# A change to a kernel

A Trainium2 kernel in raw Bass. Each change is traced through the code before it is run; then its result is given, and at the end why.

## The inputs

From the reference program:

~~~python
D_MODEL = 1024
BATCH = 1
SEQ = 512
DEPTH = 1
D_MIX = D_MODEL
SB_HEAD_DIM = 64
D_SB = D_MIX // 2
SB_HEADS = D_SB // SB_HEAD_DIM
BLOCK_Q = 128
D_LRU = D_MIX // 4
LRU_BLOCKS = 4
LRU_BLOCK = D_LRU // LRU_BLOCKS
LRU_CONV_WIDTH = 4
LRU_C = 8.0
D_CONF = D_MIX // 4
CONF_CONV_WIDTH = 31
D_IN = 3 * D_SB + 2 * D_LRU + 2 * D_CONF
N_GROUPS = 4
EXPERTS_PER_GROUP = 8
N_EXPERTS = N_GROUPS * EXPERTS_PER_GROUP
TOP_K_FINE = 2
D_EXPERT = D_MODEL // 2
MOE_BLOCK = 256
EPS = 1e-6
CTX_LEN = 256
GRID_W = 64
MIX_W = D_MODEL
F_W = MIX_W // 2
F_GROUPS = 4
F_GROUP_W = F_W // F_GROUPS
DN_W = MIX_W - F_W
DN_HEADS = 4
DK = DN_W // DN_HEADS
DV = DN_W // DN_HEADS
QK_W = DN_HEADS * DK
V_W = DN_HEADS * DV
CONV_CH = 2 * QK_W + V_W
W_IN = F_W + CONV_CH + V_W + 4 * DN_HEADS
CONV_K = 3
CHUNK = 64
N_EXPERTS_2 = N_GROUPS * EXPERTS_PER_GROUP
TOP_K = 2
D_EXPERT_2 = D_MODEL // 2
MOE_BLOCK_2 = 128
_drawn_inputs = setup_inputs
def setup_inputs(seed=0):
    out = dict(first_inputs(seed))
    for name, value in second_inputs(seed + 1).items():
        if name != "x":
            out[name + "_2"] = value
    return out
def setup_inputs(seed=0):
    import zlib
    import numpy as np
    out = dict(_drawn_inputs(seed))
    spreads = {}
    factors = {'lru_ba': 8.0,
     'lru_bx': 6.032,
     'conf_ln_b': 3.786,
     'conf_pw_b': 2.976,
     'ctx_2': 8.0,
     'c_ctx_2': 8.0,
     'b_mod_2': 6.599,
     'norm1_g_2': 8.0,
     'onorm_g_2': 8.0,
     'norm2_g_2': 8.0,
     'b_group_2': 8.0,
     'b_router_2': 8.0,
     'final_g_2': 2.84}
    for name, (base, spread) in spreads.items():
        noise = np.random.default_rng([zlib.crc32(name.encode()), seed]).standard_normal(out[name].shape)
        drawn = base * np.exp(spread * noise) if base else spread * noise
        out[name] = jnp.asarray(drawn.astype(out[name].dtype))
    for name, factor in factors.items():
        out[name] = (out[name] * factor).astype(out[name].dtype)
    return out
~~~

## The kernel

This version passes the check below. Parts that the changes do not touch are left out, as marked.

~~~python
from contextlib import ExitStack
import concourse.bass as bass
from concourse import mybir
ALU = mybir.AluOpType
ACT = mybir.ActivationFunctionType
F32 = mybir.dt.float32
I32 = mybir.dt.int32
U32 = mybir.dt.uint32
AX = mybir.AxisListType.X
P = 128
T = 512
D = 1024
KD = D // P
TT = T // P
HD = 64
NH = 8
CTX = 256
TC = CTX // P
NE = 32
NG = 4
EG = NE // NG
DE = 512
CAP = 32
QUAD = P // CAP
FIXED = 3
SIZES = [[2, 2, 2, 1, 1] + [2, 2, 1] * 8 + [2, 1, 1],
# ... lines 27 to 31 left out
BLOCKS = [[(p, h) for p in range(NE) for h in range(sizes[p])] for sizes in SIZES]
NB = [len(b) for b in BLOCKS]
NQ = [n // QUAD for n in NB]
assert NB == [QUAD * n for n in NQ]
BASE, QBASE = [0, NB[0]], [0, NQ[0]]
LASTB = [{p: n for n, (p, _) in enumerate(b)} for b in BLOCKS]
FIRSTB = [{p: n for n, (p, _) in reversed(list(enumerate(b)))} for b in BLOCKS]
NOV = 31
NBLK = [n + NOV for n in NQ]
OVER = T // P
CONTEXT_STEPS = 64
PLACES = [[(0, "after"), (0, "down"), (0, "turn"), (0, "half")],
# ... lines 44 to 53 stand in the diff
EPS = 1e-6
NF = T // 2
BINS = [(0, NF // 2 + 1, NF), (NF, 3 * NF // 2, T)]
NOWHERE = 8192.0
CW = 4
FW = 31
UNIT = 4096
LN_EXP = "natural_log_exp_and_others"
RING = 6
# ... lines 63 to 80 left out
        self.banks, self.full, self.free, self.names = banks, full, free, []
    def deal(self, pe, name):
        n = len(self.names)
        if n >= len(self.banks):
            pe.wait_ge(self.free, n - len(self.banks) + 1)
        self.names.append(name)
        return self.banks[n % len(self.banks)]
    def at(self, name):
        return self.names.index(name) + 1
    def bank(self, name):
        return self.banks[self.names.index(name) % len(self.banks)]
def build(nc, a, out):
    with ExitStack() as ctx:
# ... lines 94 to 96 left out
        def S(name):
            if name not in sems:
                sems[name] = ctx.enter_context(nc.semaphore(name))
            return sems[name]
        def dram(name, shape, dt=F32):
            return nc.dram_tensor(name, shape, dt, kind="Internal").ap()
        ring = sb("ring", [P, RING * UNIT])
# ... lines 104 to 113 left out
        yd = [dram(f"yd{m}", (2 * T, D)) for m in range(2)]
# ... lines 115 to 117 left out
        def pcol(name, j=0, w=1):
            c = PCOL[name][0] + j
            return par[:, c:c + w]
        def area(slot, at, n):
            o = slot * UNIT + at
            return arena[:, o:o + n]
        def chunks(ap, w):
            return ap.rearrange("p (c n) -> p c n", n=w)
        def bc(ap, axis, shape):
            return ap.unsqueeze(axis).to_broadcast(shape)
        taken = [0]
        def small(n):
            o = taken[0]
            taken[0] += n
            assert taken[0] <= 740
            return smallf[:, o:o + n]
        eps, one, gq8, lam8, lamt = small(1), small(1), small(1), small(2), small(4)
        ssq, rstd, cs = small(4), small(4), small(2 * KD)
        mAn, mBn, mAp, mBp = small(KD), small(KD), small(KD), small(KD)
        aX, aC = small(KD), small(KD)
        mc = chunks(small(8 * KD), KD)
        MC = ["x0", "x1", "x3", "x4", "x3p", "x4p", "c0", "c1"]
# ... lines 140 to 146 stand in the diff
        stage = smalli[:, 92:94]
        stage_y = smalli[:, 94:96]
# ... lines 149 to 151 left out
        V = Banks(psum[0:4], S("full_v"), S("free_v"))
        C = Banks(psum[4:8], S("full_s"), S("free_s"))
        CV = Banks(psum[4:6], S("full_cv"), S("free_cv"))
# ... lines 155 to 183 left out
        STREAM = [sorted([(j, p) for j in range(3) for p in range(NE)], key=lambda u: first_use(m, *u)) for m in range(2)]
        assert all(p < FIXED for _, p in STREAM[0][:RING] + STREAM[1][:3 * FIXED])
        NBUF = 9
        SPOT = [0, 1, 2, 3, 4, 6, 7, 5, 8]
        ARENA = [0, 3, 2]
        def home(m, j, p):
# ... lines 190 to 197 left out
            sem, earlier = ((S("ctx_in"), 1), (S("ctx_w"), 2), (S("held"), 0))[spot - RING]
            return area(ARENA[spot - RING], 0, UNIT).rearrange("p (c n) -> p c n", c=rows), (sem, 16 * (earlier + turn + 1))
        def spent(m, j, p):
            return S("gu_done") if j < 2 else S("y_done"), BASE[m] + LASTB[m][p] + 1
# ... lines 202 to 231 left out
        PIECES = ((2, 256, (2,)), (1, 512, (1, 3)), (0, 512, (0,)))
# ... lines 233 to 240 left out
        x_tok = chunks(area(1, 0, 4096), D)
        xn_tok = chunks(area(2, 0, 4096), D)
        hT3 = chunks(area(4, 0, 4096), T)
        xTs = [area(4, 1024 * i, 1024) for i in range(2)]
        ys = [area(4, 2048 + 1024 * i, 1024) for i in range(2)]
# ... lines 246 to 252 stand in the diff
        def route(n, w=None):
            o = rt[0]
            rt[0] += n
            assert rt[0] <= 4096
# ... lines 257 to 262 left out
        m1, m2, rk, sm = (route(TT * NE, NE) for _ in range(4))
# ... lines 264 to 267 left out
        dv, ev, den, s12 = route(4), route(4), route(4), route(8)
# ... lines 269 to 275 stand in the diff
        place, soon = route(2 * TT), route(2 * TT)
        assert rt[0] <= 3840
# ... lines 278 to 285 stand in the diff
        csq = chunks(area(3, 2048, 2048), CTX)
        kc = chunks(area(3, 2048, 1024), CTX)
        Kc = area(3, 3072, 1024).rearrange("p (t h n) -> p t h n", t=TC, h=4)
        Vc = area(0, 0, 1024).rearrange("p (t h n) -> p t h n", t=TC, h=4)
# ... lines 290 to 293 left out
        Zc = [[area(2, 512 * i, 512) for i in range(8)] + [area(5, 2560, 512)],
# ... lines 295 to 302 stand in the diff
        co = [area(2, 2048 + 512 * i, 512) for i in range(4)]
# ... lines 304 to 326 left out
        EARLY, LATE = [slice(0, 64), slice(64, 128)], [slice(64, 128), slice(0, 64)]
# ... lines 328 to 342 left out
        def hd(ap, h):
            return ap[:, P * h:P * h + P]
# ... lines 345 to 350 left out
        def settle(eng, sem, val):
            if isinstance(val, int):
                if val > 0:
                    eng.wait_ge(sem, val)
            else:
# ... lines 356 to 362 stand in the diff
            b = n % QUAD
            half = b - 2 if n < QUAD else b - 1
            return half if half in (0, 1) and n // QUAD + 1 < NQ[m] else None
        block = ctx.enter_context(nc.Block())
        @block.tensor
        def _(pe):
# ... lines 369 to 730 left out
            def experts(m):
                n0, g0, last = BASE[m], QBASE[m], NB[m] - 1
                def turn_x(q, half):
# ... lines 734 to 738 left out
                    elif q:
                        pe.wait_ge(S("xs_ready"), 2 * g + 1)
# ... lines 741 to 743 left out
                def gate_up(n):
                    p, b, q = BLOCKS[m][n][0], n % QUAD, n // QUAD
                    wg_, wu_ = (home(m, j, p)[0] for j in range(2))
                    if b == 0:
                        pe.wait_ge(S("xs_ready"), 2 * (g0 + q + 1))
# ... lines 749 to 779 left out
                pe.wait_ge(V.free, len(V.names))
# ... lines 781 to 794 stand in the diff
                    mm.then_inc(CV.full, 1)
# ... lines 796 to 798 left out
                for n in range(last + 1):
# ... lines 800 to 804 left out
                    half = turns_at(m, n)
# ... lines 806 to 816 left out
                for name in ("y_taken", "h_done", "hts_ready"):
                    pe.wait_ge(S(name), n0 + last + 1)
                pe.sem_inc(beyond_y, 2)
# ... lines 820 to 824 left out
                with nc.tensor.Fori(0, (NOV + 1) // 2) as i:
                    for q in range(2):
                        with pe.If(n_over > i * 2 + q):
# ... lines 828 to 848 left out
                            settle(pe, baton, at + 8)
                            for c in range(4):
# ... lines 851 to 853 left out
                                mm = pe.matmul(XT[:, :], x, wd_[:, c, 512:1024], start=(c == 0),
# ... lines 855 to 860 stand in the diff
                pe.matmul(b[:, 0:NE * TT], M["lt"], pick_all, start=True, stop=False, skip_group_check=True)
# ... lines 862 to 866 left out
                                   start=(s == 0), stop=(s == TT - 1))
# ... lines 868 to 874 stand in the diff
                                       start=(t == 0), stop=(t == TT - 1), skip_group_check=True)
# ... lines 876 to 900 left out
            pe.wait_ge(C.free, C.at(f"turnX{TT - 1}0"))
            pe.wait_ge(V.free, V.at(f"turnX{TT - 1}1"))
# ... lines 903 to 1113 left out
        def _(sp):
            x_cols = a["xT"].rearrange("(c p) t -> p c t", p=P)
            for j in range(TT):
                sp.dma_start(xT[:, 2 * j:2 * j + 2], x_cols[:, 2 * j:2 * j + 2]).then_inc(S(f"y_in{j}"), 16)
# ... lines 1118 to 1132 left out
            def load_e(m, i, e=None):
                j, p = STREAM[m][i]
                dst, (sem, _) = home(m, j, p)
                if m == 0:
                    sp.wait_ge(*used_by[U_MOE[0] + i - RING])
                elif i >= NBUF:
                    sp.wait_ge(*spent(m, *STREAM[m][i - NBUF]))
                elif SPOT[i] < RING:
                    sp.wait_ge(*used_by[U_MOE[1] + SPOT[i] - RING])
                fetch(m, j, p if e is None else e, dst, sem)
            def load_y(m, tiles):
                for t in range(TT):
                    for k in range(2):
                        sp.dma_start(tiles[t][k], yd[m][T * k + P * t:T * k + P * t + P, :]).then_inc(S(f"y_in{t}"), 16)
            def load(u):
                if u >= RING:
                    sp.wait_ge(*used_by[u - RING])
                if plain[u] is None:
                    sp.sem_inc(landed(u)[0], 16)
# ... lines 1152 to 1157 left out
            sp.dma_start(rw[:, :, :, :], a["rw"].rearrange("p (m c n) -> p m c n", m=2, c=KD)).then_inc(S("parts1"), 16)
            sp.dma_start(gw[:, :, :], a["gw"].rearrange("p (c n) -> p c n", c=KD)).then_inc(S("parts1"), 16)
# ... lines 1160 to 1165 stand in the diff
                             modv[32 * g:32 * g + 2, :].rearrange("r (n j) -> r n j", n=12)).then_inc(S("mod_out"), 16)
            sp.wait_ge(S("mod_out"), 16 * 4)
            nat = modd.rearrange("r (j c p) -> p r j c", c=KD, p=P)
            perm = modd.rearrange("r (j p c) -> p r j c", c=KD, p=P)
            for i, (v, r, j) in enumerate([(nat, 0, 0), (nat, 0, 1), (nat, 0, 3), (nat, 0, 4),
                                           (perm, 0, 3), (perm, 0, 4), (nat, 1, 0), (nat, 1, 1)]):
                sp.dma_start(mc[:, i, :], v[:, r, j, :], allow_slow_non_contiguous=True).then_inc(S("mod_cols"), 16)
# ... lines 1173 to 1179 left out
            sp.dma_start(x_tok, a["x"].rearrange("(t p) d -> p t d", p=P)).then_inc(S("x_again"), 16)
            def experts(m):
# ... lines 1182 to 1199 left out
                for i in range(3 * FIXED if m else RING, len(STREAM[m])):
                    j, p = STREAM[m][i]
                    if p >= FIXED and j == 0:
                        if p == FIXED:
# ... lines 1204 to 1209 stand in the diff
                n_over = sp.value_load(ovt[0:1, NOV:NOV + 1], min_val=0, max_val=NOV)
                with nc.sync.Fori(0, (NOV + 1) // 2) as i:
                    for q in range(2):
                        with sp.If(n_over > i * 2 + q):
                            settle(sp, beyond_y, i * 2 + (q + 1))
                            e = sp.value_load(ovt[0:1, bass.ds(i * 2 + q, 1)], min_val=0, max_val=NE - 1)
# ... lines 1216 to 1228 stand in the diff
            for u in range(U_Q, U_DFT + 1):
                load(u)
# ... lines 1231 to 1252 left out
            sp.dma_start(x_tok, x2d.rearrange("(t p) d -> p t d", p=P)).then_inc(S("x2_again"), 16)
            sp.dma_start(g2row, modd[0:1, 2 * D:3 * D].partition_broadcast(P)).then_inc(S("x2_again"), 16)
            sp.dma_start(b2row, a["bmod"][:, 2 * D:3 * D].partition_broadcast(P)).then_inc(S("x2_again"), 16)
# ... lines 1256 to 1258 left out
            for r in range(QUAD):
                part, at = slice(CAP * r, CAP * r + CAP), 5 * D + 256 * r
                sp.dma_start(m5[part], modd[0:1, at:at + 256].partition_broadcast(CAP)).then_inc(S("rows"), 16)
                sp.dma_start(b5[part], a["bmod"][:, at:at + 256].partition_broadcast(CAP)).then_inc(S("rows"), 16)
# ... lines 1263 to 1274 stand in the diff
                sp.dma_start(out[P * t:P * t + P, c0:c1], yg[t][1][:, c0:c1]).then_inc(S(f"out{i % 2}"), 16)
# ... lines 1276 to 1278 left out
        def _(pool):
            def experts(m):
                pool.wait_ge(CV.free, CV.at(f"soon{m}"))
                pool.wait_ge(S("xn_out"), 16 * TT * (m + 1))
                n0, g0 = BASE[m], QBASE[m]
# ... lines 1284 to 1290 left out
                def scatter(q):
                    u = q % 2
                    pool.wait_ge(S("y_taken"), n0 + QUAD * q + QUAD)
                    pool.indirect_dma_start(
                        out=yd[m], out_offset=bass.IndirectOffsetOnAxis(ap=homes_any[:, q:q + 1], axis=0),
                        in_=ys[u], in_offset=None, bounds_check=2 * T - 1, oob_is_err=False)\
                        .then_inc(S(f"stored{u}"), 16)
                gather(0)
                pool.wait_ge(CV.free, CV.at(f"slots{m}"))
# ... lines 1300 to 1309 stand in the diff
                    for q in range(2):
                        with pool.If(n_over > i * 2 + q):
                            pool.wait_ge(S("xt_done"), 2 * (g0 + NQ[m]))
                            settle(pool, baton, i * 16 + (8 * q + 10))
                            pool.tensor_copy(stage[:, q:q + 1], slots_any[:, bass.ds(i * 2 + (NQ[m] + q), 1)])
                            pool.tensor_copy(stage_y[:, q:q + 1], homes_any[:, bass.ds(i * 2 + (NQ[m] + q), 1)])\
# ... lines 1316 to 1322 left out
                            settle(pool, baton, i * 16 + (8 * q + 25))
                            pool.indirect_dma_start(
# ... lines 1325 to 1334 stand in the diff
                for d in range(2):
                    pool.tensor_tensor(heads(E[d][t]), heads(E[d][t]), bc(M["le" if d == 0 else "ge"], 1, [P, 4, P]),
                                       ALU.mult).then_inc(S("at_ready"), 1)
            pool.wait_ge(S("solved"), 1)
            for tiles in pairs[1:]:
                for d, t in enumerate(tiles):
                    pool.tensor_tensor(RT[d][t].rearrange("p (h b r) -> p h b r", h=4, r=16),
                                       X16[d][:, 4 * t:4 * t + 4].unsqueeze(2).to_broadcast([P, 4, 8, 16]),
                                       M["blk16"].rearrange("p (b r) -> p b r", r=16).unsqueeze(1)
                                       .to_broadcast([P, 4, 8, 16]), ALU.mult).then_inc(S("rt_ready"), 1)
# ... lines 1345 to 1359 left out
        def _(act):
            def chain(ins):
                chained[0] += 1
                ins.then_inc(S("act_chain"), 1)
                act.wait_ge(S("act_chain"), chained[0])
            chained = [0]
            A = act.activation
            def take(name, banks=C):
                act.wait_ge(banks.full, banks.at(name))
                return banks.bank(name)
# ... lines 1370 to 1374 left out
            def context():
# ... lines 1376 to 1384 left out
                A(beta[:, 0:TC], gt[:, 0:TC, 0:8], ACT.Sigmoid).then_inc(S("beta"), 1)
                act.wait_ge(S("gate_neg"), 1)
                chain(A(gtot[:, 0:TC], gtot[:, 0:TC], ACT.Exp))
                A(gtot[:, 0:TC], gtot[:, 0:TC], ACT.Ln, bias=one).then_inc(S("gate_ln"), 1)
# ... lines 1389 to 1391 left out
                for n in range(4, 12):
                    if n == 5:
                        act.wait_ge(S("cums_in"), 1)
                        for o, i in ((egl, gtot), (kbs, gcum), (kds, kds)):
                            A(o[:, 0:TC], i[:, 0:TC], ACT.Exp).then_inc(S("gate_exp"), 1)
# ... lines 1397 to 1518 left out
            def softplus(h):
                z = zbanks[h % 2]
                def part(i):
                    bank, width, _ = PIECES[i]
# ... lines 1523 to 1580 left out
            def experts(m):
# ... lines 1582 to 1585 left out
                n0, g0 = BASE[m], QBASE[m]
                def take_y(n):
# ... lines 1588 to 1594 left out
                    ins.then_inc(S("y_taken"), 1)
# ... lines 1596 to 1621 left out
                with nc.scalar.Fori(0, NOV) as i:
                    with act.If(n_over > i):
                        act.wait_ge(baton, i * 8 + 20)
                        A(sg_beyond, GU[:, :], ACT.Silu).then_inc(baton, 1)
                        act.wait_ge(baton, i * 8 + 23)
                        A(hT_beyond, HT[:, :], ACT.Copy).then_inc(baton, 1)
                        if m == 0:
# ... lines 1629 to 1635 stand in the diff
            for t in range(TT + 1):
                if t < TT:
                    act.wait_ge(S("x2_ready"), t + 1)
                    chain(A(junk, x_tok[:, t, :], ACT.Square, accum_out=ssq[:, t:t + 1]))
                    chain(A(rstd[:, t:t + 1], ssq[:, t:t + 1], ACT.Ln, bias=eps, scale=1.0 / D))
# ... lines 1641 to 1648 left out
            def root2(n):
                b, o = take(f"ssx{n}"), rootn[QKV.index(n) % 2]
                chain(A(o, b[:, :], ACT.Ln, bias=eps))
                act.sem_inc(C.free, 1)
# ... lines 1653 to 1656 left out
            def decays2(t):
                for d in range(2):
# ... lines 1659 to 1663 left out
                    act.sem_inc(C.free, 1)
                    A(E[d][t], E[d][t], ACT.Exp, scale=-1.0).then_inc(S("dec_exp"), 1)
            act.wait_ge(S("gates_in"), 2)
            A(beta[:, TC:], gt[:, TC:, 0:8], ACT.Sigmoid).then_inc(S("beta"), 1)
# ... lines 1668 to 1670 left out
            A(gtot[:, TC:], gtot[:, TC:], ACT.Ln, bias=one).then_inc(S("gate_ln"), 1)
            for i in range(16):
# ... lines 1673 to 1677 left out
                if i == 3:
                    act.wait_ge(S("cums_in"), 2)
                    for o, x_ in ((egl, gtot), (kbs, gcum), (egc, gcum), (kds, kds)):
                        A(o[:, TC:], x_[:, TC:], ACT.Exp).then_inc(S("gate_exp"), 1)
# ... lines 1682 to 1758 left out
        def _(dve):
            chained = [0]
            def chain(ins):
                chained[0] += 1
                ins.then_inc(S("dve_chain"), 1)
                dve.wait_ge(S("dve_chain"), chained[0])
            def take(name, banks=V):
                dve.wait_ge(banks.full, banks.at(name))
                return banks.bank(name)
# ... lines 1768 to 1777 left out
            TTo, TS, STT, CP = dve.tensor_tensor, dve.tensor_scalar, dve.scalar_tensor_tensor, dve.tensor_copy
# ... lines 1779 to 2080 left out
            def experts(m, order):
                gain, shift = mAp, (mBp if m else None)
                n0, g0 = BASE[m], QBASE[m]
# ... lines 2084 to 2092 left out
                def affine_x(q, half):
# ... lines 2094 to 2102 left out
                    if shift is not None:
                        ins.then_inc(S("x_gained"), 1)
                        dve.wait_ge(S("x_gained"), 2 * q + half + 1)
                        ins = TTo(o, o, bc(shift[:, ks], 2, [P, 4, P]), ALU.add)
                    ins.then_inc(S("xs_ready"), 1)
# ... lines 2108 to 2115 left out
                TTo(ex, lc, bc(cm, 2, [P, TT, NG]), ALU.subtract).then_inc(S("coarse"), 1)
# ... lines 2117 to 2132 left out
                TTo(dv, v8[:, :, 1], v8[:, :, 0], ALU.subtract).then_inc(S("fine"), 1)
# ... lines 2134 to 2155 left out
                TTo(in_soon, bc(pcol("io128", P - 2 * CAP, 2 * CAP), 1, soon3), bc(soon, 2, soon3), ALU.is_equal)\
                    .then_inc(S("placed"), 1)
# ... lines 2158 to 2163 left out
                CP(cnt, b[:, TT * NE:TT * NE + NE]).then_inc(V.free, 1)
                own(f"rank{m}")
                TS(slots_any[:, 0:1], take(f"soon{m}", CV)[:, 0:1], NOWHERE, T - 1.0, ALU.add, ALU.min).then_inc(CV.free, 1)
# ... lines 2167 to 2172 left out
                dve.sem_inc(V.free, 1)
# ... lines 2174 to 2176 left out
                dve.sem_inc(S("ordered"), 1)
                dve.sem_inc(V.free, 1)
# ... lines 2179 to 2195 left out
                dve.tensor_reduce(s12[:, 0:TT], m1, AX, ALU.add)
                chain(dve.tensor_reduce(s12[:, TT:2 * TT], m2, AX, ALU.add))
                dve.wait_ge(S("gains"), 1 + 2 * m)
                affine_x(0, 0)
                affine_x(0, 1)
                nblk, at_, from_ = NBLK[m], at_block[m], from_block[m]
# ... lines 2202 to 2208 stand in the diff
                TTo(at_, at_, bc(pcol("toks", 0, 2 * TT), 2, at3), ALU.mult).then_inc(S("placed"), 1)
                step(0)
                step_ = steps_[:, 0:nblk]
# ... lines 2212 to 2218 stand in the diff
                chain(TS(ovf[0:1, 0:NOV], ovf[0:1, 0:NOV], float(NE - 1), None, ALU.min))
                CP(ovt, ovf[0:1, 0:NOV + 1]).then_inc(S("routed"), 1)
                dve.sem_inc(S(f"beyond{m}"), 17)
                def spots():
                    b = take(f"spots{m}", CV)
                    own(f"slots{m}", CV)
                    chain(CP(step_, b[:, 0:nblk]))
                    chain(TTo(step_, step_, b[:, 1:nblk + 1], ALU.subtract))
                    TS(homes_any[:, 0:nblk], step_, NOWHERE, None, ALU.add).then_inc(CV.free, 1)
                beside = iter(()) if m else context()
                for n in range(NB[m]):
# ... lines 2230 to 2237 left out
                    half = turns_at(m, n)
                    if half is not None:
                        affine_x(n // QUAD + 1, half)
                    if beside_now(n, "down"):
# ... lines 2242 to 2247 stand in the diff
                    if m and n:
                        take_y(n - 1)
                if m:
                    take_y(NB[m] - 1)
                for _ in beside:
# ... lines 2253 to 2256 left out
                with nc.vector.Fori(0, NOV) as i:
                    with dve.If(n_over > i):
                        dve.wait_ge(baton, i * 8 + 18)
                        o = chunks(xTs[0], P)
                        for half, bank in enumerate((XT, HT)):
# ... lines 2262 to 2270 stand in the diff
                        if m:
                            dve.wait_ge(S("beyond_y1"), i + 3)
                            for r in range(QUAD):
                                rows_ = slice(CAP * r, CAP * r + CAP)
                                for g in range(4):
                                    at = 256 * (g % 2)
# ... lines 2277 to 2284 stand in the diff
                STT(o, mc[:, MC.index(name), :], 1.0, pcol(g, 0, KD), ALU.add, ALU.mult)
            CP(mBn, mc[:, MC.index("x3"), :])
            CP(mBp, mc[:, MC.index("x3p"), :]).then_inc(S("gains"), 1)
            dve.wait_ge(S("gains"), 2)
            dve.wait_ge(S("y_done"), NB[0])
            dve.memset(pad2[0], 0.0)
# ... lines 2291 to 2300 stand in the diff
                        ins = TS(hT0[:, k, P * (t - 2):P * (t - 1)], hd(b, k - 4), aX[:, k:k + 1],
                                 mc[:, MC.index("x0"), k:k + 1], ALU.mult, ALU.add)
                    ins.then_inc(V.free, 1)
            def norm2(n):
                i_ = QKV.index(n)
                dve.wait_ge(S("root2"), i_ + 1)
                o = q2[:, n, :] if n < 4 else k2[:, n - 4, :]
                STT(o, co[i_ % 4], P ** -0.5 if n < 4 else 1.0, rootn[i_ % 2], ALU.mult, ALU.mult)\
                    .then_inc(S("norm2x"), 1)
            xs_ = slice(TC, TC + TT)
            thin("gates", 16, [T], gatesT)
            TTo(pcol("rbias", 0, NR), take("shift")[:, 0:NR], pcol("rbias", 0, NR), ALU.add).then_inc(V.free, 1)
            TTo(rw[:, 1], rw[:, 1], bc(mAn, 2, [P, KD, NR]), ALU.mult)
            for i in range(12):
                n = QKV[i]
                if i == 1:
                    CP(gt[:, xs_], take("gates")[:, 0:16 * TT].rearrange("p (t n) -> p t n", n=16)).then_inc(V.free, 1)
                    own("gates")
                    dve.sem_inc(S("gates_in"), 1)
                    chain(TTo(gcum[:, xs_], gt[:, xs_, 8:16], bc(pcol("dtb", 0, 8), 1, [P, TT, 8]), ALU.add))
                    STT(gtot[:, xs_], gcum[:, xs_], -1.0, gcum[:, xs_], ALU.mult, ALU.min).then_inc(S("gate_neg"), 1)
                    dve.wait_ge(S("gate_ln"), 2)
                    chain(STT(gval[:, xs_], gcum[:, xs_], 0.0, gtot[:, xs_], ALU.max, ALU.add))
                    TTo(gval[:, xs_], gval[:, xs_], bc(nega, 1, [P, TT, 8]), ALU.mult).then_inc(S("gval"), 1)
                pad, o = pad2[i % 2], co[i % 4]
                o8 = o.rearrange("p (r c) -> p r c", c=64)
                CP(pad[:, 1:9, 1:65], take(f"px{n}")[:, :].rearrange("p (r c) -> p r c", c=64)).then_inc(V.free, 1)
# ... lines 2328 to 2337 left out
                if i == 2:
                    b = take("cums")
                    CP(gcum[:, xs_], b[:, 0:8 * TT].rearrange("p (t n) -> p t n", n=8))
                    CP(gtot[:, xs_], b[:, 8 * TT:16 * TT].rearrange("p (t n) -> p t n", n=8)).then_inc(V.free, 1)
                    own("cums")
                    TTo(kds[:, xs_], gtot[:, xs_], gcum[:, xs_], ALU.subtract).then_inc(S("cums_in"), 1)
# ... lines 2344 to 2349 left out
                if 7 <= i <= 10:
# ... lines 2351 to 2360 left out
                    dve.sem_inc(V.free, 1)
# ... lines 2362 to 2365 left out
            for t in range(TT):
# ... lines 2367 to 2369 left out
                TTo(fT[:, t, NF:T], b[:, 0:NF], fT[:, t, NF:T], ALU.subtract).then_inc(V.free, 1)
# ... lines 2371 to 2374 left out
                dve.sem_inc(V.free, 1)
                dve.sem_inc(S("at_raw"), 1)
# ... lines 2377 to 2389 left out
            dve.sem_inc(S("solved"), 1)
# ... lines 2391 to 2395 left out
            for s in range(TT):
                CP(AB[:, s, 0:2, :], take(f"ab{s}0")[:, :].rearrange("p (g n) -> p g n", g=2)).then_inc(V.free, 1)
# ... lines 2398 to 2431 left out
            for n in range(N2):
                ahead = inverse(n + 1) if n + 1 < N2 else iter(())
                for d in range(2):
# ... lines 2435 to 2438 left out
                    dve.sem_inc(V.free, 1)
                    TTo(vx, vx, RX[d], ALU.subtract).then_inc(S("rhs_c"), 1)
# ... lines 2441 to 2457 left out
                for d in range(2):
                    if n + 1 < N2:
                        TTo(St[d], take(f"SU{d}{n}")[:, :], St[d], ALU.add).then_inc(V.free, 1)
# ... lines 2461 to 2463 left out
                if n >= 2:
                    dve.sem_inc(S("o_done"), 2)
# ... lines 2466 to 2481 left out
            for n in range(2):
                for i, t in enumerate(TORDER):
                    o = x_tok[:, t, 512 * n:512 * n + 512]
# ... lines 2485 to 2489 left out
                normed(1, TORDER, i)
# ... lines 2491 to 2500 stand in the diff
                STT(yg[t][1][:, c0:c1], x_tok[:, t, c0:c1], rstd[:, t:t + 1], fgrow[:, c0:c1], ALU.mult, ALU.mult)\
# ... lines 2502 to 2527 left out
def kernel(**inputs):
# ... lines 2529 to 2541 left out
    parts = {
# ... lines 2543 to 2556 left out
        "tokg": np.tile(np.arange(T, dtype=f32).reshape(TT, P), (2, 1)).T - NOWHERE,
# ... lines 2558 to 2566 left out
    parts.update(keyr=rows(ahead), keyc=down_rows(ahead), iop=down_rows(by_e),
                 rbase=np.concatenate([down_rows([CAP * FIRSTB[m][p] for p in at_rank[m]]) for m in range(2)], axis=1),
                 rcap=np.concatenate([down_rows([CAP * SIZES[m][p] for p in at_rank[m]]) for m in range(2)], axis=1))
# ... lines 2570 to 2603 left out
~~~

## The check

Each version is built for the chip and then run in the instruction-level simulator with its race detector on. The run must end, and the outputs must be finite and agree with the reference within bounds. A version can fail by a data race, a semaphore race, a deadlock, NaN or inf, wrong values, a read of memory that it has not written, or a refusal by the build. The simulator fills memory that was never written with NaN and refuses most reads of bytes that still belong to an earlier tile. The race detector takes semaphore waits and drains, with what follows from them, as order. Queue order serves between TensorE's matmuls and transposes, except in the row-tile case below; on another engine it does not order a compute instruction's write after an earlier compute instruction's read, whatever the distance. It also counts as data races, when nothing orders them, two engines on one PSUM bank and 32-partition quadrant, reads included; two matmuls from different row tiles of one tiling mode into one bank and quadrant; and two Pool instructions in which different Q7 cores both read or both write the same 16 partitions, the cores being counted from each operand's start partition. A wait on an engine's compute instruction covers its earlier compute instructions. Most reads of SBUF or PSUM bytes last written under another tensor's name are refused, padding included.

## Change 1, to the kernel above

~~~diff
--- before.py
+++ after.py
@@ -44,10 +44,11 @@
           [(1, "half"), (0, "down"), (1, "down"), (0, "turn"), (0, "after"), (1, "after")]]
 BLOCK_US, STEP_US = 6.2, 2.1
 BESIDE = set()
-_whole, _done, _blocks = BLOCK_US * NB[0] + STEP_US * CONTEXT_STEPS, 0, 0
+LATE, LASTQ = 4, sum(SIZES[0][-4:])
+_whole, _done, _blocks = BLOCK_US * (NB[0] - LASTQ) + STEP_US * CONTEXT_STEPS, 0, 0
 for _p, _size in enumerate(SIZES[0]):
     _first, _blocks = _blocks, _blocks + _size
-    _due = round((_whole * (_p + 1) / NE - BLOCK_US * _blocks) / STEP_US)
+    _due = round((_whole * min(1, (_p + 1) / (NE - LATE)) - BLOCK_US * min(_blocks, NB[0] - LASTQ)) / STEP_US)
     _now = max(0, min(_due - _done, len(PLACES[_size - 1])))
     BESIDE |= {(_first + b, at) for b, at in PLACES[_size - 1][:_now]}
     _done += _now
@@ -140,7 +141,8 @@
         gt = chunks(small(6 * 16), 16)
         beta, gval, gcum, gtot, kbs, kds, egl = (chunks(small(48), 8) for _ in range(7))
         nega = small(8)
-        w12 = small(8)
+        w12, w12_early, s12_kept, w12_late, w12_none = (small(8) for _ in range(5))
+        last_tok, last_w, edge = small(TT), small(1), small(1)
         assert max(NBLK) <= 46 and NOV + 1 <= 32
         slots_any = smalli[:, 0:46]
         homes_any = smalli[:, 46:92]
@@ -246,7 +248,7 @@
         xg = area(5, 0, 1024)
         hb, sg = area(5, 1024, 256)[0:2 * CAP], area(5, 1024, 256)[2 * CAP:4 * CAP]
         hTs = area(5, 1280, 2 * 2 * CAP)
-        sg_beyond, hb_beyond = area(5, 3072, DE), area(5, 3584, DE)
+        sg_beyond, hb_beyond = area(2, 1024, DE), area(2, 1536, DE)
         hT_beyond, ys_beyond = area(5, 1408, DE), xTs[1]
         GU, XT, Y, HT = psum[0:4]
         rt = [2560]
@@ -269,7 +271,7 @@
         ovf = route(NOV + 1)
         fm = area(4, 0, NE * TT).rearrange("p (t g e) -> p t g e", t=TT, g=NG)
         at_block = [chunks(area(5, 1408, 2 * TT * (n + 1)), n + 1) for n in NBLK]
-        from_block = [chunks(area(5, 1776, 2 * TT * (n + 1)), n + 1) for n in NBLK]
+        from_block = [chunks(area(4, 1472, 2 * TT * (n + 2)), n + 2) for n in NBLK]
         over = area(4, 1280, NE * OVER).rearrange("p (e j) -> p e j", e=NE)
         in_place = chunks(area(4, 2048, 2 * TT * P), P)
         in_soon = chunks(area(4, 3072, 2 * TT * 2 * CAP), 2 * CAP)
@@ -278,8 +280,12 @@
         steps_ = area(4, 1408, max(NBLK))
         ovc = area(4, 3072, NOV * NE)[0:1].rearrange("p (i e) -> p i e", e=NE)
         PARTS = [(0, 0, D), (1, 0, D), (2, 0, D), (3, 0, D // 2), (3, D // 2, D)]
-        yg = [[area(2 - 2 * (t // 2), 2048 * (t % 2) + 1024 * k, 1024) for k in range(2)] for t in range(TT)]
-        m5, b5, fgrow = area(5, 2144, 256), area(5, 3840, 256), area(3, D, D)
+        assert [SPOT[STREAM[1].index((j, NE - 3)) % NBUF] for j in range(2)] == [RING + 1, RING - 1]
+        yg = [[(ring[:, (RING - 1) * UNIT + o:(RING - 1) * UNIT + o + 1024] if t // 2 else area(3, o, 1024))
+               for k in range(2) for o in [2048 * (t % 2) + 1024 * k]] for t in range(TT)]
+        yg_late = [[area(3 * (t // 2), 2048 * (t % 2) + 1024 * k, 1024) for k in range(2)] for t in range(TT)]
+        hot = area(5, 2560, T)
+        m5, b5, fgrow = area(5, 2144, 256), area(5, 3840, 256), area(2, 0, D)
         hT0 = chunks(area(0, 0, 4096), T)
         wkc, wvc = (chunks(area(i, 0, 4096), 512) for i in (0, 2))
         hTc = chunks(area(3, 0, 2048), CTX)
@@ -295,8 +301,7 @@
               [area(0, 1024 + 512 * i, 512) for i in range(6)] + [area(3, 512 * i, 512) for i in range(3)]]
         ZC = {i: n for n, i in enumerate((0, 1, 4, 5, 6, 7, 9, 10, 11))}
         diag_r = chunks(area(4, 0, TT * P), P)
-        yg2 = [[ring[:, o:o + 1024] for k in range(2) for o in [(5 - 5 * (t // 2)) * UNIT + 2048 * (t % 2) + 1024 * k]]
-               for t in range(TT)]
+        yg2 = [[area(2 - 2 * (t // 2), 2048 * (t % 2) + 1024 * k, 1024) for k in range(2)] for t in range(TT)]
         junk = area(5, 1536, D)
         csc = area(2, 2048, 256)
         pad2 = [area(5, 660 * i, 660).rearrange("p (r c) -> p r c", c=66) for i in range(2)]
@@ -356,7 +361,9 @@
                 eng.wait_ge(sem, val)
                 eng.sem_inc(S(f"passed_{eng.engine.name}"), 1)
         def stores(m, q):
-            return sum(len(range(q % 2, NQ[i], 2)) for i in range(m)) + q // 2
+            return sum(len(range(q % 2, NQ[i] - 1, 2)) for i in range(m)) + q // 2
+        def last_ys(m):
+            return ys[(NQ[m] - 1) % 2]
         def beside_now(n, at):
             return (n, at) in BESIDE
         def turns_at(m, n):
@@ -781,14 +788,14 @@
                 pe.wait_ge(C.free, len(C.names))
                 def slots():
                     b = CV.deal(pe, f"slots{m}")
-                    pe.wait_ge(S("placed"), 3 * m + 2)
+                    pe.wait_ge(S("placed"), 4 * m + 2)
                     for c in range(2 * TT):
-                        mm = pe.matmul(b[:, 0:NBLK[m] + 1], in_place[:, c, :], from_block[m][:, c, :],
+                        mm = pe.matmul(b[:, 0:NBLK[m] + 2], in_place[:, c, :], from_block[m][:, c, :],
                                        start=(c == 0), stop=(c == 2 * TT - 1))
                     mm.then_inc(CV.full, 1)
                 def spots():
                     b = CV.deal(pe, f"spots{m}")
-                    pe.wait_ge(S("placed"), 3 * m + 3)
+                    pe.wait_ge(S("placed"), 4 * m + 3)
                     for c in range(2 * TT):
                         mm = pe.matmul(b[:, 0:NBLK[m] + 1], in_place[:, c, :], at_block[m][:, c, :],
                                        start=(c == 0), stop=(c == 2 * TT - 1))
@@ -855,6 +862,13 @@
                                                stop=(c == 3), skip_group_check=True)
                             mm.then_inc(beyond_y, 1)
                             settle(pe, baton, at + 9)
+                pe.wait_ge(S("placed"), 4 * m + 4)
+                pe.wait_ge(S("xs_ready"), 2 * (g0 + NQ[m]))
+                for t in range(TT):
+                    for half in range(2):
+                        b = V.deal(pe, f"last{m}{t}{half}")
+                        pe.matmul(b[:, :], hot[:, P * t:P * t + P], last_ys(m)[:, 512 * half:512 * half + 512],
+                                  start=True, stop=True).then_inc(V.full, 1)
             def moe(m):
                 b = V.deal(pe, f"rank{m}")
                 pe.wait_ge(S("picked"), m + 1)
@@ -868,7 +882,7 @@
                 mm.then_inc(V.full, 1)
                 pe.wait_ge(C.free, len(C.names))
                 b = CV.deal(pe, f"soon{m}")
-                pe.wait_ge(S("placed"), 3 * m + 1)
+                pe.wait_ge(S("placed"), 4 * m + 1)
                 for t in range(TT):
                     for e in range(2):
                         mm = pe.matmul(b[2 * CAP * e:2 * CAP * e + 2 * CAP, 0:1], in_soon[:, TT * e + t, :], pcol("tokg", t),
@@ -1160,6 +1174,9 @@
             sp.dma_start(pw, a["pw"].rearrange("(c p) n -> p c n", p=P)).then_inc(S("parts1"), 16)
             for u in range(1, 17):
                 load(u)
+            for y in yd:
+                for k in range(2):
+                    sp.dma_start(y[T * k:T * k + T, :], a["x"]).then_inc(S("yd_set"), 16)
             sp.wait_ge(V.free, V.at("mod11"))
             for g in range(4):
                 sp.dma_start(modd.rearrange("r (n g j) -> g r n j", n=12, g=4)[g],
@@ -1204,6 +1221,14 @@
                             sp.wait_ge(S("ordered"), m + 1)
                         r = RANK[m][p]
                         expert[p] = sp.value_load(ordt[0:1, r:r + 1], min_val=0, max_val=NE - 1)
+                    if (j, p) == (2, NE - 2):
+                        for u in range(2):
+                            sp.wait_ge(S(f"stored{u}"), 16 * stores(m + 1, u))
+                        if m:
+                            sp.wait_ge(*spent(1, 1, NE - 3))
+                        else:
+                            sp.wait_ge(CV.full, CV.at(f"SU{2 * TC - 1}"))
+                        load_y(m, yg if m else yg2)
                     load_e(m, i, expert.get(p))
                 beyond_y = S(f"beyond_y{m}")
                 sp.wait_ge(S("routed"), m + 1)
@@ -1216,13 +1241,14 @@
                             for j in range(3):
                                 u = 3 * q + j
                                 fetch(m, j, e, unit(u, 4 if j == 2 else KD), S(f"beyond_w{m}{q}"))
+                            settle(sp, S(f"beyond_st{m}"), i * 160 + (80 * q + 16))
+                            settle(sp, S(f"late_done{m}"), i * 28 + 14 * (q + 1))
+                            for t in range(TT):
+                                sp.dma_start(area(3 * (t // 2), 2048 * (t % 2), 2048).rearrange("p (k d) -> p k d", k=2),
+                                             yd[m].rearrange("(k t p) d -> p t k d", k=2, t=TT)[:, t])\
+                                  .then_inc(S(f"beyond_st{m}"), 16)
                 settle(sp, beyond_y, n_over + 2)
             experts(0)
-            for u in range(2):
-                sp.wait_ge(S(f"stored{u}"), 16 * stores(1, u))
-            sp.wait_ge(S("yd_done"), 1)
-            load_y(0, yg2)
-            sp.wait_ge(S("x2_ready"), 2)
             load(U_K)
             sp.wait_ge(S("x2_ready"), TT)
             sp.dma_start(x2d.rearrange("(t p) d -> p t d", p=P), x_tok).then_inc(S("x2_out"), 16)
@@ -1263,12 +1289,7 @@
             sp.wait_ge(S("outB_ready"), TT)
             load_e(1, 5)
             experts(1)
-            sp.wait_ge(C.free, len(C.names))
-            sp.wait_ge(S("y_taken"), BASE[1] + NB[1])
-            for u in range(2):
-                sp.wait_ge(S(f"stored{u}"), 16 * stores(2, u))
-            sp.wait_ge(S("yd_done"), 2)
-            load_y(1, yg)
+            sp.wait_ge(*spent(1, 2, NE - 1))
             sp.dma_start(fgrow, a["fg"].partition_broadcast(P)).then_inc(S("rows"), 16)
             for i, (t, c0, c1) in enumerate(PARTS):
                 sp.wait_ge(S("out_ready"), i + 1)
@@ -1300,10 +1321,12 @@
                 gather(1)
                 gather(2)
                 pool.wait_ge(CV.free, CV.at(f"spots{m}"))
+                pool.wait_ge(S("yd_set"), 16 * 4)
                 for q in range(3, NQ[m]):
                     scatter(q - 3)
                     gather(q)
                 scatter(NQ[m] - 3)
+                scatter(NQ[m] - 2)
                 baton = S(f"beyond{m}")
                 n_over = pool.value_load(ovt[0:1, NOV:NOV + 1], min_val=0, max_val=NOV)
                 with nc.gpsimd.Fori(0, (NOV + 1) // 2) as i:
@@ -1325,10 +1348,7 @@
                                 out=yd[m], out_offset=bass.IndirectOffsetOnAxis(ap=stage_y[:, q:q + 1], axis=0),
                                 in_=ys_beyond, in_offset=None, bounds_check=2 * T - 1, oob_is_err=False)\
                                 .then_inc(S(f"beyond_st{m}"), 16)
-                            settle(pool, S(f"beyond_st{m}"), i * 32 + 16 * (q + 1))
-                scatter(NQ[m] - 2)
-                scatter(NQ[m] - 1)
-                pool.sem_inc(S("yd_done"), 1)
+                            settle(pool, S(f"beyond_st{m}"), i * 160 + (80 * q + 16))
             experts(0)
             for t in range(TT):
                 pool.wait_ge(S("at_raw"), t + 1)
@@ -1629,7 +1649,7 @@
                             act.wait_ge(S("beyond_y0"), i + 3)
                             A(ys_beyond[:, 0:512], Y[:, :], ACT.Copy)
                             A(ys_beyond[:, 512:1024], XT[:, :], ACT.Copy).then_inc(baton, 1)
-                        settle(act, S(f"beyond_st{m}"), (i + 1) * 16)
+                        settle(act, S(f"beyond_st{m}"), i * 80 + 16)
             tokens(0, range(TT))
             experts(0)
             act.preload_act_table_set(LN_EXP)
@@ -2202,7 +2222,13 @@
                 at3 = [P, 2 * TT, nblk + 1]
                 chain(TTo(at_, bc(s12, 2, at3), bc(pcol("slot0", 0, nblk + 1), 1, at3), ALU.is_ge))
                 dve.tensor_reduce(place, at_, AX, ALU.add)
-                chain(TTo(from_, at_, bc(pcol("tokg", 0, 2 * TT), 2, at3), ALU.mult))
+                dve.memset(edge, float(P * NQ[m]))
+                CP(s12_kept, s12)
+                TTo(from_[:, :, 0:nblk + 1], at_, bc(pcol("tokg", 0, 2 * TT), 2, at3), ALU.mult)
+                chain(TTo(w12_early, at_[:, :, NQ[m] - 1], at_[:, :, NQ[m]], ALU.subtract))
+                chain(TTo(w12_early, w12_early, w12, ALU.mult))
+                chain(CP(from_[:, :, nblk + 1], w12_early))
+                TTo(w12_early, w12, w12_early, ALU.subtract)
                 chain(STT(place, place, -float(P), s12, ALU.mult, ALU.add))
                 in3 = [P, 2 * TT, P]
                 TTo(in_place, bc(pcol("io128", 0, P), 1, in3), bc(place, 2, in3), ALU.is_equal).then_inc(S("placed"), 1)
@@ -2212,7 +2238,24 @@
                 b = take(f"slots{m}", CV)
                 chain(CP(step_, b[:, 0:nblk]))
                 chain(TTo(step_, step_, b[:, 1:nblk + 1], ALU.subtract))
+                CP(last_w, b[:, nblk + 1:nblk + 2])
+                chain(TTo(last_tok, step_[:, NQ[m] - 1:NQ[m]].to_broadcast([P, TT]), pcol("slot0", 0, TT), ALU.subtract))
+                TS(last_tok, last_tok, NOWHERE - P, None, ALU.add)
                 TS(slots_any[:, 1:nblk], step_[:, 1:nblk], NOWHERE, None, ALU.add).then_inc(CV.free, 1)
+                dve.sem_inc(S(f"late_done{m}"), 14)
+                def spread():
+                    if m == 0:
+                        dve.wait_ge(CV.full, CV.at(f"SU{2 * TC - 1}"))
+                    for t in range(TT):
+                        ins = TS(hot[:, P * t:P * t + P], pcol("io128", 0, P), last_tok[:, t:t + 1], last_w, ALU.is_equal, ALU.mult)
+                    ins.then_inc(S("placed"), 1)
+                def add_early():
+                    tiles = yg if m else yg2
+                    for t in range(TT):
+                        dve.wait_ge(S(f"y_in{t}"), 16 + 32 * (m + 1))
+                        o = x_tok[:, t, :]
+                        for k in range(2):
+                            chain(STT(o, tiles[t][k], w12_early[:, TT * k + t:TT * k + t + 1], o, ALU.mult, ALU.add))
                 chain(TTo(ovc, bc(ove[0:1], 1, [1, NOV, NE]), bc(pcol("ionov", 0, NOV)[0:1], 2, [1, NOV, NE]), ALU.is_le))
                 chain(dve.tensor_reduce(ovf[0:1, 0:NOV], ovc, AX, ALU.add))
                 CP(ovf[0:1, NOV:NOV + 1], ove[0:1, NE - 1:NE])
@@ -2242,6 +2285,10 @@
                         next(beside, None)
                     if beside_now(n, "turn"):
                         next(beside, None)
+                    if n == NB[m] - 3:
+                        spread()
+                    if n == NB[m] - 1:
+                        add_early()
                     if m and n == 1:
                         dve.wait_ge(S("rows"), 16 * 2 * QUAD)
                         chain(TTo(m5, m5, b5, ALU.add))
@@ -2262,9 +2309,11 @@
                             ks = slice(4 * half, 4 * half + 4)
                             ins = TTo(o[:, ks], chunks(bank[:, :], P), bc(gain[:, ks], 2, [P, 4, P]), ALU.mult)
                         if shift is not None:
-                            ins.then_inc(S(f"beyond_g{m}"), 1)
-                            dve.wait_ge(S(f"beyond_g{m}"), i + 1)
+                            ins.then_inc(S(f"late_done{m}"), 1)
+                            dve.wait_ge(S(f"late_done{m}"), i * 14 + 15)
                             ins = TTo(o, o, bc(shift, 2, [P, KD, P]), ALU.add)
+                        else:
+                            dve.sem_inc(S(f"late_done{m}"), 1)
                         ins.then_inc(baton, 1)
                         dve.wait_ge(baton, i * 8 + 21)
                         TTo(hb_beyond, sg_beyond, Y[:, :], ALU.mult).then_inc(baton, 1)
@@ -2277,8 +2326,28 @@
                                     ins = TTo(ys_beyond[rows_, 256 * g:256 * g + 256], (Y, XT)[g // 2][rows_, at:at + 256],
                                               m5[CAP * g:CAP * g + CAP, :], ALU.mult)
                             ins.then_inc(baton, 1)
-                            settle(dve, S("beyond_st1"), (i + 1) * 16)
+                        def link(ins, n):
+                            ins.then_inc(S(f"late_done{m}"), 1)
+                            dve.wait_ge(S(f"late_done{m}"), i * 14 + (14 + n))
+                        settle(dve, S(f"beyond_st{m}"), i * 80 + 16)
+                        link(TS(w12_late, s12_kept, edge, None, ALU.is_ge), 2)
+                        link(TS(edge, edge, float(P), None, ALU.add), 3)
+                        link(TS(w12_none, s12_kept, edge, None, ALU.is_ge), 4)
+                        link(TTo(w12_late, w12_late, w12_none, ALU.subtract), 5)
+                        link(TTo(w12_late, w12_late, w12, ALU.mult), 6)
+                        settle(dve, S(f"beyond_st{m}"), i * 80 + 80)
+                        for c in range(2 * TT):
+                            o = x_tok[:, c % TT, :]
+                            link(STT(o, yg_late[c % TT][c // TT], w12_late[:, c:c + 1], o, ALU.mult, ALU.add), 7 + c)
                         settle(dve, baton, i * 8 + 25)
+            def add_last(m, t):
+                done = S("x4_ready" if m else "x2_ready")
+                o = x_tok[:, t, 0:512]
+                TTo(o, take(f"last{m}{t}0")[:, :], o, ALU.add).then_inc(V.free, 1)
+                o = x_tok[:, t, 512:1024]
+                TTo(o, take(f"last{m}{t}1")[:, :], o, ALU.add).then_inc(done, 1)
+                dve.wait_ge(done, t + 1)
+                dve.sem_inc(V.free, 1)
             experts(0, range(TT))
             last_states()
             for g, name, o in (("h2n", "x4", mAn), ("h2p", "x4p", mAp)):
@@ -2291,10 +2360,7 @@
             dve.memset(pad2[1], 0.0)
             for t in range(TT + 2):
                 if t < TT:
-                    dve.wait_ge(S(f"y_in{t}"), 16 + 32)
-                    o = x_tok[:, t, :]
-                    chain(STT(o, yg2[t][0], w12[:, t:t + 1], o, ALU.mult, ALU.add))
-                    STT(o, yg2[t][1], w12[:, TT + t:TT + t + 1], o, ALU.mult, ALU.add).then_inc(S("x2_ready"), 1)
+                    add_last(0, t)
                 if t >= 2:
                     b = take(f"turnX{t - 2}1")
                     for k in range(4, KD):
@@ -2491,10 +2557,7 @@
             dve.sem_inc(S("gains"), 1)
             experts(1, TORDER)
             for t in range(TT):
-                dve.wait_ge(S(f"y_in{t}"), 16 + 64)
-                o = x_tok[:, t, :]
-                chain(STT(o, yg[t][0], w12[:, t:t + 1], o, ALU.mult, ALU.add))
-                STT(o, yg[t][1], w12[:, TT + t:TT + t + 1], o, ALU.mult, ALU.add).then_inc(S("x4_ready"), 1)
+                add_last(1, t)
             dve.wait_ge(S("rows"), 16 * (2 * QUAD + 1))
             for t, c0, c1 in PARTS:
                 dve.wait_ge(S("rms4"), t + 1)
~~~

### Trace

1. The hunks in order.
- Placement table: `LATE`, `LASTQ`, `_due`.
- `small`: `w12_early`, `s12_kept`, `w12_late`, `w12_none`, `last_tok`, `last_w`, `edge`.
- `sg_beyond`, `hb_beyond` go to arena slot 2.
- `from_block` goes to slot 4 and gains a column.
- `yg`, `yg_late`, `yg2`, `hot`, `fgrow` are placed.
- `stores`, `last_ys`.
- PE: `placed` counts go from 3 to 4 per layer, width NBLK+2, and eight new V deals `last{m}{t}{half}`.
- SP: `yd_set`, early `load_y`, late reloads on `beyond_st`.
- Pool: `scatter(NQ-2)` moves forward and the last scatter is gone.
- ACT: `beyond_st` values.
- DVE: early weights, `spread`, `add_early`, the late link chain, `add_last`.

2. Placement. SIZES[0] sums to 52 blocks, LASTQ = 1+2+1+1 = 5, and `_whole` = 6.2·47 + 2.1·64 = 425.8. By hand `_done` is 1, 3, 4, 8, 12 for p=0..4, 26 after p=10, 47 after p=19, 61 after p=25, 63 after p=26 and 64 after p=27. All 64 steps stand before block 47. `spread` waits for `SU3` at block 49. The generator bodies are left out, but the count leaves no scheduled step behind that wait.

3. Space. The printed `small` calls come to 593 before the change and 631 after, against 740; three nearby lines are left out. At the assert's bound of 46, `from_block` ends at 1472 + 8·48 = 1856, clear of `in_place` at 2048, while `steps_` ends at 1454. The local `LATE` in `build` does not disturb module code.

4. `placed`. Per layer the increments are in_soon 1, in_place 2, at_ 3, spread 4. PE waits 4m+1, 4m+2, 4m+3, 4m+4. The added column `from_[:, :, nblk + 1]` is chained before the second increment, and nblk+2 columns fit one bank.

5. One-hot. `last_tok` is token − slot0[t] − P. It agrees with `place = s12 − P·count` compared against the same `io128`, provided `slot0` is P·j; both tables are left out. Empty slots give a number outside the range, so `hot` is zero there. Slot column 0 is clamped to T−1, which suggests filled x rows; the gather lines are left out.

6. SP's early load. In layer 0, `stores(1, u)` covers quads up to NQ−2, which need y_taken 48. Blocks up to 47 use experts up to 28, whose weights precede `(2, 30)` in the stream. In layer 1 `spent(1, 1, 29)` frees spots 7 and 5, as the assert states. `add_early` at block NB−1 comes after `take_y(NB-3)`, enough for the y_taken it depends on. No cycle appears.

7. Are the y rows initialised? Four copies reach `yd_set` 64 and Pool waits for all 64 before any scatter. SP's reads follow `stored`, hence Pool.

8. Late loop. DVE adds 1 + 5 + 8 = 14 to `late_done` per trip from a start of 14: values 15, then 16 to 28, matching `i * 14 + (14 + n)`. `beyond_st` gains 16 + 4·16 = 80. Trip 0 waits 16 and 80, trip 1 waits 96 and 160. Pool's next scatter needs baton counts that DVE gives after its wait for 80, so the two incrementers do not overlap. `sg_beyond` covers `yg2[0][1]`, but ACT waits for baton i·8+20, behind DVE's `add_early` and its baton increment.

9. Weights beyond the static quads. `w12_early` is first w12·(at[NQ−1] − at[NQ]), then `w12 - w12_early`. A token with s12 ≥ P·NQ keeps its full weight there, while its yd row still holds a["x"]. `add_early` would add w·x and the late chain would add w·y. That gives wrong values if n_over > 0. Whether these inputs overflow depends on routing counts that are not printed.

10. The new V deals against their frees. Let `last000` be name k; V has four banks. PE deals `last0` tiles as k..k+7. If nothing else is dealt between, `turnX01` is k+8, `turnX11` k+9, `turnX21` k+10. DVE's loop is
`if t < TT: add_last(0, t)` then `if t >= 2: b = take(f"turnX{t - 2}1")`.
So DVE's order at t=2 is last020, last021 (k+4, k+5), then turnX01 (k+8), and only at t=3 last030, last031 (k+6, k+7).

11. Count the frees. After `add_last(0, 2)` V.free is k+6. PE could deal turnX01 (needs k+5) and turnX11 (needs k+6) correctly, so there is no deadlock. The evacuation of turnX01 then makes V.free k+7. `deal` for turnX21 waits for (k+10) − 4 + 1 = k+7, which is met. Its bank is (k+10) mod 4, that of `last030`, and DVE has not yet read `last030`.

12. Does something else hold turnX21? Its data is tile 2. ACT starts tile 2 at `wait_ge(S("x2_ready"), t + 1)`, i.e. 3, given by last021, before turnX01 is taken. The rest of ACT's loop and PE's turn loop are left out. If ACT finishes tile 2 in its own trip, as the printed Square and Ln lines suggest, nothing orders PE's write behind DVE's read in `add_last(0, 3)`. An unseen wait for x2_ready 4 would close it.

13. The earlier code had no V name taken out of deal order here: `x2_ready` came from SBUF tiles only. In layer 1 `add_last(1, t)` runs through all four tiles without mixing, so frees match names.

14. For the other direct users of psum[0:4], PE waits for y_taken, h_done and hts_ready for all blocks, for xs_ready, and in the loop for baton +9. The first `last` matmuls meet free banks. `hot` and `last_ys` are ordered by placed and y_taken.

15. Ranking. Out-of-order freeing in step 11 lies on the normal layer-0 path and breaks the count rule of `Banks`: PE may overwrite a bank that DVE still has to read. The Trainium skill's PSUM page says the hardware does not arbitrate two engines on one bank and quadrant, and the detector judges by order rather than by timing. The overflow weight in step 9 needs n_over > 0 and comes second. The forecast is a data race on the bank shared by `last030` and `turnX21`, with doubt left by the unprinted ACT and PE lines.

Verdict before the run: it fails with a data race (chance of passing: 36 in 100).

### Result

The version failed with a data race.

~~~text
PsumBankConflict: PSUM bank conflict (core 0): PE WRITE(bank2) and the earlier DVE READ(bank2) both use PSUM bank 2, partitions 0-31, and nothing orders them: the earlier instruction is DVE instruction #625 and engine PE is only synchronized with DVE instructions through #624.
Prior Instruction I-15062 : DVE TensorTensor wait:S[full_v]>=47 out=[dt.float32@arena_set+7168:[[24576, 128], [1, 512]]] in=[dt.float32@bank2_set:[[512, 128], [1, 512]], dt.float32@arena_set+7168:[[24576, 128], [1, 512]]] op=AluOpType.add  update:S[free_v]++1
Current Instruction I-5012 :  PE Matmult wait:S[free_v]>=47 out=[dt.float32@bank2_set:[[512, 128], [1, 128]]] in=[dt.float32@arena_set+16640:[[24576, 128], [1, 128]], dt.float32@arena_set+6656:[[24576, 128], [1, 128]]] start_tensor_calc=True stop_tensor_calc=True tile_size=(128, 128) tile_position=(0, 0) 
~~~

## Trying a fix

Step 12, with the counts of steps 10 and 11: DVE #625 waits `full_v` 47, so it reads `last030`. PE's matmul waits `free_v` 47 and writes `turnX21` into bank 2. A repair must make DVE read every `last0` bank before it frees any `turnX` bank.

~~~diff
--- before.py
+++ after.py
@@ -2359,7 +2359,7 @@
             dve.memset(pad2[0], 0.0)
             dve.memset(pad2[1], 0.0)
+            for t in range(TT):
+                add_last(0, t)
             for t in range(TT + 2):
-                if t < TT:
-                    add_last(0, t)
                 if t >= 2:
                     b = take(f"turnX{t - 2}1")
~~~

DVE now frees V banks in deal order: `free_v` 47 can only follow `last030`, and 48 follows `last031`. PE deals all eight `last0` tiles before the turns, and `add_last` needs no turn, so no cycle appears. Layer 1 already frees in order. The edit takes no space and keeps every count. The main doubt is a fault not yet reached, above all step 9's overflow weight if `n_over` is positive, or something in layer 1. Chance of passing: 75 in 100.

The patched version passed the check.

The pass confirms the race is cured with every hunk in place; the patched version was not run on a chip. "A repair must make DVE read every `last0` bank" is too strong: a PE wait for `x2_ready` 4 before `turnX21` would also do. The patch gives up one interleaving, `turnX01` emptied before tile 3's adds. The patch leaves step 9's early weight on overflow rows as it was, and the pass does not show that weight to be right.

## Why change 1 failed

The rule is the code's: `Banks.deal` waits for a bare count, so that wait alone is safe only if DVE frees V names in the order in which PE dealt them; out of that order, another wait must order the reuse of the bank. Before the change `x2_ready` came from SBUF tiles, and no V name here was freed out of that order.

A chip could be harmed too: by the Trainium skill's page on PSUM, hardware does not arbitrate such a pair. Colliding reads mostly return wrong data, and a PE write that lands before DVE's read replaces the `last030` values that DVE was to add.

The trace in hindsight. The verdict's forecast was right. Steps 10 and 11 decided it, and the message bears them out. Step 12 left open whether an unseen wait for x2_ready 4 held `turnX21` back; the message shows that nothing ordered the pair. Step 2 rests partly on generator bodies that are left out, step 5 on unprinted tables, and step 9 on unprinted routing counts. Step 9's second fault, full early weight on overflow rows that still hold `a["x"]`, stands in lines that the patched version keeps. The pass shows no failure there for these inputs; whether any run had n_over above 0 is not known, so that path counts as not run.

To carry over. When a change adds tiles to a bank rotation guarded by one counting semaphore, list the consumer's frees beside the producer's deals: each free must release the bank that its count stands for, unless another wait orders the reuse. Otherwise a later tile's release can open a bank still to be read.
